# A change to a kernel

A Trainium2 kernel in raw Bass. Each change is traced through the code before it is run; then its result is given, and at the end why.

## The inputs

From the reference program:

~~~python
D_MODEL = 1024
BATCH = 1
SEQ = 2048
DEPTH = 1
EXPAND = 2
D_MIX = EXPAND * D_MODEL
D_CONV = D_MIX // 2
D_GMLP = D_MIX - D_CONV
CONV_GROUPS = 8
CONV_GROUP_DIM = D_CONV // CONV_GROUPS
GMLP_HEADS = 8
GMLP_HEAD_DIM = D_GMLP // GMLP_HEADS
CONV_WIDTH = 31
CONV_HALF = CONV_WIDTH // 2
CHUNK = 128
EPS = 1e-6
D_IN = 3 * D_CONV + 3 * D_GMLP
SPLITS = (D_CONV, 2 * D_CONV, 3 * D_CONV, 3 * D_CONV + D_GMLP, 3 * D_CONV + 2 * D_GMLP)
_first_inputs = first_inputs
_narrow_inputs = first_inputs
D_MIX_2 = D_MODEL
HYENA_WIDTH = D_MIX_2 // 2
POOL_WIDTH = D_MIX_2 - HYENA_WIDTH
HYENA_ORDER = 2
N_DIRECTIONS = 2
SHORT_CONV = 3
FILTER_EMB = 33
FILTER_BANDS = (FILTER_EMB - 1) // 2
FILTER_HIDDEN = 64
FAST_DECAY_PCT = 0.3
SLOW_DECAY_PCT = 1.5
DECAY_TARGET = 1e-2
POOL_WINDOWS = (2, 4, 8, 16)
POOL_GROUP = POOL_WIDTH // len(POOL_WINDOWS)
HYENA_IN = (HYENA_ORDER + 1) * HYENA_WIDTH
PROJ_WIDTH = HYENA_IN + HYENA_WIDTH + 2 * POOL_WIDTH
GRID_W = 64
ATT_HEADS = 8
def setup_inputs(seed=0):
    out = dict(first_inputs(seed))
    for name, value in second_inputs(seed + 1).items():
        if name != "x":
            out[name + "_2"] = value
    for name, value in third_inputs(seed + 2).items():
        if name != "x":
            out[name + "_3"] = value
    return out
def setup_inputs(seed=0):
    import zlib
    import numpy as np
    out = dict(_drawn_inputs(seed))
    spreads = {}
    factors = {'b_out_3': 8.0}
    for name, (base, spread) in spreads.items():
        noise = np.random.default_rng([zlib.crc32(name.encode()), seed]).standard_normal(out[name].shape)
        drawn = base * np.exp(spread * noise) if base else spread * noise
        out[name] = __import__('jax').numpy.asarray(drawn.astype(out[name].dtype))
    for name, factor in factors.items():
        out[name] = (out[name] * factor).astype(out[name].dtype)
    return out
~~~

## The kernel

This version passes the check below. Parts that the changes do not touch are left out, as marked.

~~~python
import math
from contextlib import ExitStack
import numpy as np
import concourse.bass as bass
from concourse import mybir
F32 = mybir.dt.float32
F32R = mybir.dt.float32r
ACT = mybir.ActivationFunctionType
ALU = mybir.AluOpType
AXX = mybir.AxisListType.X
S_LEN = 2048
D = 1024
# ... lines 13 to 20 left out
    def up(self, ev):
        self.n[0] += self.step
        if self.c.counting:
            assert ev not in self.at, ev
            self.at[ev] = self.n[0]
        assert self.at[ev] == self.n[0], ev
        return self.sem, self.step
# ... lines 28 to 34 left out
    def wait_ge(self, sem, value):
        return self
    def then_inc(self, sem, value):
        return self
# ... lines 39 to 45 left out
        self.c, self.banks = c, banks
        self.restart()
        self.bank, self.before = {}, {}
# ... lines 49 to 53 left out
        self.before[key] = self.held.get(b)
# ... lines 55 to 59 left out
def make_context(nc, ctx, A):
# ... lines 61 to 70 left out
    def dsig(name, on=None):
        return sig(name, on, 16)
    c.sig, c.dsig = sig, dsig
# ... lines 74 to 78 left out
    c.banks = Banks(c, c.P)
# ... lines 80 to 111 left out
    c.GD = nc.dram_tensor("g_tiles", (24, 128, S_LEN), F32, kind="Internal").ap()
    c.const_ld, c.const_ms = dsig("const_ld"), sig("const_ms")
    c.by_act, c.by_dve = sig("bank_read_by_act"), sig("bank_read_by_dve")
# ... lines 115 to 123 left out
    return c.by_act[key] if key in c.by_act.at else c.by_dve[key]
def take_bank(e, c, key, banks=None):
    banks = banks or c.banks
    p = banks.take(key)
    before = banks.before[key]
    if before is not None:
        e.wait_ge(*emptied(c, before))
    return p
# ... lines 132 to 184 left out
def out_half(e, c, p, KT, yh, yl, WO, h, before=None):
# ... lines 186 to 256 left out
    L = S_LEN
# ... lines 258 to 320 left out
def b1_layout(c):
    L = c.b1 = K()
    R0, R2, view, take = c.R0, c.R2, c.view, c.take
    param_cols(c)
    L.ss, L.rstd = view("b1_ss", take(16), 16), view("b1_rstd", take(16), 16)
    L.ms, L.cs = view("b1_ms", take(16), 16), view("b1_cs", take(8), 8)
    L.rows = [view(f"b1_x{i}", R0 + 16384 + i * 1024, 1024) for i in range(16)]
    L.wa = view("w_ada", R0, 4, 8, 512)
    L.xt = [view(f"x_t{tb}", o, 8, 512) for tb, o in enumerate((R2 + 10240, R2 + 14336, R0 + 16384, R0 + 24576))]
    L.wg = [view(f"w_gate{q}", R2 + 1024 * q, 8, 128) for q in range(2)]
# ... lines 331 to 333 left out
    L.W = Stream(c, 1, R2, 4, tiles, lambda n: 2 if n > 40 and n % 2 else 1)
    L.srow = view("ada_row", R2 + 8192, 2048)
    L.grow, L.brow = view("gate_row_sb", R2 + 10240, 1024), view("gate_bias", R2 + 11264, 1024)
    L.tmp = view("ht_tmp", R2 + 6144, 4, 512)
    L.junk = view("b1_junk", R2 + 6144, 1024)
    L.praw = view("par_raw", R2 + 8192, 4, 128)
    o = R2 + 10240
    L.AP = [view("conv_in0", o, 2080), view("conv_in1", o + 2080, 2080)]
    L.CV = view("conv_acc", o + 4160, 2048)
    L.sgt = view("b1_sig", o + 6208, 2, 512)
    L.ost = view("b1_ost", o + 7232, 2, 512)
    L.bst = view("v_stats", take(384), 16, 24)
    L.mv, L.rs = view("v_mv", take(32), 16, 2), view("v_rs", take(16), 16)
    L.s2 = view("x1_ss", take(32), 2, 16)
    L.WO = view("wo1", R0, 16, 2048, r=True)
    L.woraw = view("wo1_raw", R2 + 12288, 4, 1024)
    L.LD = view("o1_ld", R2, 4, 1024)
    L.BT, L.wsT = view("sg_bias", R2 + 4096, 8, 128), view("w_s_t", R2 + 5120, 8, 128)
    L.fg, L.gate = view("final_g", R2 + 6144, 1024), view("gate_b", R2 + 7168, 1024)
    p = [R2 + 8192, R2 + 12288]
    L.yh = [view(f"o1_yh{q}", p[q], 2, 1024, r=True) for q in range(2)]
    L.yl = [view(f"o1_yl{q}", p[q] + 2048, 2, 1024, r=True) for q in range(2)]
    L.sq = [view(f"o1_sq{q}", p[q] + 1024, 1024) for q in range(2)]
    L.red = [view(f"o1_red{q}", p[q] + 3072, 256) for q in range(2)]
    L.mu = [view(f"o1_mu{q}", p[q] + 3328, 128) for q in range(2)]
    L.rsd = [view(f"o1_rsd{q}", p[q] + 3456, 128) for q in range(2)]
    L.X, L.CB = view("o1_x", R2 + 16384, 1024), [L.LD[:, 0, :], view("o1_conv", R2 + 17408, 1024)]
    L.T = [view(f"o1_t{q}", p[q], 1024) for q in range(2)] * 8
    L.T[15] = L.CB[1]
    L.sq0 = view("o1_sq_first", p[0] + 2048, 1024)
    L.GR = c.nc.dram_tensor("gate_row", (1024,), F32, kind="Internal").ap()
    L.VR = c.nc.dram_tensor("v_rows", (S_LEN, D), F32, kind="Internal").ap()
    L.slots, n = [], 0
    for ch in range(8):
# ... lines 368 to 381 left out
    L.conv, jobs = {}, []
    for at, s in enumerate(L.slots):
        many = {"glu": 4, "a": 4, "gate": 4, "bg": 2, "u": 2, "v": 6, "conv": 62}.get(s[0], 0)
        L.conv[at], jobs = jobs[:many], jobs[many:]
        if s[0] == "conv":
            jobs = [(s[1], h, j) for h in range(2) for j in range(31)]
    L.conv_rest = jobs
    L.ostr, L.sgr, L.sg_user = {}, {}, {}
# ... lines 390 to 397 left out
    L.ost_at = {n: s for s, n in L.ostr.items()}
    sig, dsig = c.sig, c.dsig
    L.par_zero, L.par_ld, L.par_tr = sig("par_zero"), dsig("par_ld"), sig("par_turned")
    L.x_ld = [dsig(f"x_ld{q}") for q in range(4)]
    L.ost_out = [dsig(f"b1_out{q}", L.x_ld[q]) for q in range(2)]
    L.wa_ld = [dsig(f"w_ada_ld{q}") for q in range(2)]
    L.brow_ld = dsig("gate_bias_ld")
    L.stat, L.scaled = sig("b1_row_stats"), sig("b1_rows_scaled")
    L.ada, L.ms_done = sig("ada_done"), sig("ada_shift_scale")
    L.gate_st = dsig("gate_row_st")
    L.pads = sig("conv_pads")
    L.conv_step = sig("conv_step")
    L.cv_out = [dsig(f"conv_out{h}") for h in range(2)]
    L.ws_ld = [dsig(f"w_scale_ld{q}", s) for q, s in enumerate(L.wa_ld + [L.brow_ld, L.gate_st])]
    L.bn = sig("v_stats_done")
    L.wo_ld = [dsig(f"wo_ld{r}") for r in range(4)]
    L.wo_hi, L.wo_lo_dve, L.wo_lo_pool = sig("wo_hi"), sig("wo_lo_dve"), sig("wo_lo_pool")
    c.wo_ld, c.wo_hi, c.wo_lo_dve, c.wo_lo_pool = L.wo_ld, L.wo_hi, L.wo_lo_dve, L.wo_lo_pool
    L.mv_done, L.o_ld, L.c_ld = sig("v_mean_var"), [dsig(f"o1_ld{q}") for q in range(4)], dsig("o1_const_ld")
    L.o_act, L.o_dve, L.o_pool, L.o_pe = sig("o1_act"), sig("o1_dve"), sig("o1_pool"), sig("o1_pe")
    L.x_in = [dsig(f"x_in{q}", s) for q, s in enumerate(L.cv_out + L.o_ld[2:4])]
    L.cv_ld = [L.o_ld[0], dsig("o1_conv_ld", L.brow_ld)]
    L.xin, L.x1_st = dsig("o1_x_ld"), dsig("x1_st")
def b1_sp(e, c):
    L, A = c.b1, c.A
# ... lines 423 to 434 left out
        for ch, h, j in steps:
# ... lines 436 to 471 left out
    L = c.b1
# ... lines 473 to 480 left out
    L = c.b1
# ... lines 482 to 487 left out
    L = c.b1
    e.dma_start(L.CB[i % 2].rearrange("p (k t) -> p k t", k=8), by_channels(c.Y[0:8], i)).then_inc(*L.cv_ld[i % 2].up(("conv", i)))
def b1_gate_load(e, c, i):
    L = c.b1
    e.dma_start(L.LD[:, 1, :].rearrange("p (k t) -> p k t", k=8), by_channels(c.GD[0:8], i)).then_inc(*L.o_ld[1].up(i))
def b1_v_load(e, c, i):
    L = c.b1
    e.dma_start(L.LD[:, 2, :], L.VR[i * 128:(i + 1) * 128, :]).then_inc(*L.o_ld[2].up(i))
def b1_u_load(e, c, i):
    L = c.b1
    e.dma_start(L.LD[:, 3, :].rearrange("p (k t) -> p k t", k=8), by_channels(c.Y[8:16], i)).then_inc(*L.o_ld[3].up(i))
def b1_out_sp(e, c):
    L = c.b1
# ... lines 501 to 503 left out
    for i in range(16):
# ... lines 505 to 521 left out
        if i:
            e.wait_ge(*L.x1_st[i - 1])
# ... lines 524 to 532 left out
    L = c.b1
    return [c.proj[1, 46, ("v", 14)], c.w_lo[1, 47], c.by_act["v", 46, 3, 14], L.bn[3, 14, 1], L.cv_out[0][7], L.cv_out[1][7],
            L.ost_out[0].end(), L.ost_out[1].end(), L.wo_lo_dve[1, 10], L.wo_lo_pool[1, 11]]
def b1_act(e, c):
    L, A, col = c.b1, c.A, c.col
# ... lines 538 to 585 left out
    for s in L.slots:
# ... lines 587 to 597 left out
        elif s[0] in ("glu", "bg"):
# ... lines 599 to 606 left out
        elif s[0] in ("gate", "v"):
            r = L.ostr[s]
            if s[0] == "gate":
# ... lines 610 to 614 left out
                e.dma_start(c.GD[ch][:, tb * 512:(tb + 1) * 512], L.ost[:, r % 2, :]).then_inc(*L.ost_out[r % 2].up((1, r)))
# ... lines 616 to 636 left out
    L = c.b1
    if r >= 2:
        e.wait_ge(*L.ost_out[r % 2][1, r - 2])
        before = L.ost_at[r - 2]
# ... lines 641 to 643 left out
    L = c.b1
# ... lines 645 to 647 left out
    L, A = c.b1, c.A
# ... lines 649 to 665 left out
    L, q = c.b1, i % 2
# ... lines 667 to 676 left out
    L, q = c.b1, i % 2
# ... lines 678 to 687 left out
def b1_out_act(e, c):
    L, A = c.b1, c.A
# ... lines 690 to 699 left out
    def result(i):
        s, T = L.s2[:, 0, i:i + 1], L.T[i]
        e.wait_ge(*L.o_pool["x", i])
        e.activation(T, L.X, ACT.Square, accum_out=s).then_inc(*L.o_act.up(("xsq", i)))
# ... lines 704 to 706 left out
        e.dma_start(c.X1[i * 128:(i + 1) * 128, :], L.X).then_inc(*L.x1_st.up(i))
        e.activation(T, L.X, ACT.Square, accum_out=L.s2[:, 1, i:i + 1]).then_inc(*L.o_act.up(("x1sq", i)))
# ... lines 709 to 735 left out
    L, col = c.b1, c.col
# ... lines 737 to 784 left out
        for ch, h, j in steps:
# ... lines 786 to 834 left out
    L = c.b1
# ... lines 836 to 838 left out
    L = c.b1
# ... lines 840 to 858 left out
    L, q = c.b1, i % 2
# ... lines 860 to 877 left out
    L, q = c.b1, i % 2
# ... lines 879 to 904 left out
    L = c.b1
# ... lines 906 to 947 left out
    L = c.b1
# ... lines 949 to 991 left out
    L = c.b1
# ... lines 993 to 996 left out
def b1_pe(e, c):
    L = c.b1
    e.wait_ge(*c.const_ld["pair"])
    e.wait_ge(*c.const_ms["zb"])
    p = take_bank(e, c, "par")
# ... lines 1002 to 1005 left out
    def ada(n):
        p = take_bank(e, c, ("ada", n))
# ... lines 1008 to 1011 left out
    def turn(tb):
        e.wait_ge(*L.scaled[4 * tb + 3])
        for k in range(8):
            p = take_bank(e, c, ("ht", 1, 8 * tb + k))
# ... lines 1016 to 1024 left out
    pc = take_bank(e, c, "adac")
# ... lines 1026 to 1035 left out
    for s in L.slots:
        if s[0] in ("glu", "a", "gate", "bg", "u"):
            kind, n, ch, tb = s
            p = take_bank(e, c, s)
            e.wait_ge(*c.w_lo[1, n])
            L.W.cols(e, p, n, tb, pieces(tb) if n == 0 else range(8)).then_inc(*c.proj.up((1, n, tb)))
        elif s[0] == "v":
            kind, n, g, i = s
            p = take_bank(e, c, s)
# ... lines 1045 to 1053 left out
    for i in range(15):
# ... lines 1055 to 1064 left out
        for h in range(2):
            p = take_bank(e, c, ("out", 1, i, h))
# ... lines 1067 to 1072 left out
def b1_last_out(e, c):
    L = c.b1
    yh, yl, WO = L.yh[1], L.yl[1], L.WO
    p = [take_bank(e, c, ("out", 1, 15, h)) for h in range(2)]
# ... lines 1077 to 1094 left out
def b1_gate_row(e, c, q):
    L = c.b1
    p = take_bank(e, c, ("gate", q))
# ... lines 1098 to 1101 left out
def b1_first_pe(e, c, i):
    L = c.b1
    if i == 4:
        e.wait_ge(*L.c_ld["ws"])
        wsr = L.X.rearrange("p (a b) -> p a b", b=128)
        for g in range(2):
            p = take_bank(e, c, ("wsT", g))
# ... lines 1109 to 1111 left out
    elif i == 6:
        for g in range(2):
            p = take_bank(e, c, ("sum", g))
# ... lines 1115 to 1118 left out
def b1_means(e, c, i):
    L = c.b1
    p = take_bank(e, c, ("st", i))
# ... lines 1122 to 1124 left out
    for g in range(2):
        p = take_bank(e, c, ("sp", i, g))
# ... lines 1127 to 1130 left out
def x1_load(e, c, i):
    if i >= 8:
        e.wait_ge(*c.rows_tr[2, 8 * (i // 4 - 2) + 7])
    e.wait_ge(*c.b1.x1_st[i])
    e.dma_start(c.b2.rows[:, i % 8, :], c.X1[i * 128:(i + 1) * 128, :]).then_inc(*c.row_ld[i % 8].up((2, i)))
def x1_scaled(e, c, i):
    L = c.b2
# ... lines 1138 to 1140 left out
def x1_turn(e, c, n):
    L, tb, k = c.b2, n // 8, n % 8
    p = take_bank(e, c, ("ht", 2, n))
# ... lines 1144 to 1158 left out
    L = c.b2 = K()
    R0, R2, view, sig, dsig = c.R0, c.R2, c.view, c.sig, c.dsig
# ... lines 1161 to 1163 left out
    L.W = Stream(c, 2, R2, 3, [(w_in, q * 128) for q in cols], lambda n: 1)
    o = R2 + 8192
    L.rows = view("b2_rows", o, 8, 1024)
# ... lines 1167 to 1228 left out
def o2_signals(c):
# ... lines 1230 to 1232 left out
    L.u_ld, L.z_ld, L.yp_ld = dsig("y2_u_ld", H.u_ld[0]), [dsig(f"y2_z_ld{r}", H.a_ld[r]) for r in range(2)], [dsig(f"y2_p_ld{r}", H.a_ld[2 + r]) for r in range(2)]
    L.pg_ld, L.x_ld = dsig("post_g_ld"), [dsig("o2_x_ld0", B.xin), dsig("o2_x_ld1")]
    L.x2_st = [dsig(f"x2_st{r}", H.b_ld[r]) for r in range(2)]
    c.more_banks += [L.hb, L.tb, L.sb]
def b1_done(c):
    L = c.b1
    return [L.o_pe["out", 15, 1], L.o_act["rstd2", 1], L.o_dve["x1", 15], L.o_pool["x", 15], L.x1_st[15]]
# ... lines 1240 to 1249 left out
def b2_sp(e, c):
    L, A = c.b2, c.A
    for s in L.slots:
# ... lines 1253 to 1263 left out
        elif s[0] == "zh":
# ... lines 1265 to 1267 left out
            e.dma_start(c.GD[q][:, tb * 512:(tb + 1) * 512], L.ost[:, r % 4, :]).then_inc(*c.ost_out[r % 4].up((2, r)))
# ... lines 1269 to 1277 left out
        elif s[0] == "turn":
            n = s[1]
            e.wait_ge(*c.by_act["turn", n, 3])
            e.dma_start(c.GD[8 + n], L.ST).then_inc(*L.st_out.up(n))
# ... lines 1282 to 1297 left out
def b2_act(e, c):
    L, B = c.b2, c.b1
    for s in L.slots:
# ... lines 1301 to 1316 left out
        elif s[0] in ("zp", "zh"):
# ... lines 1318 to 1322 left out
            elif r == 0:
                e.wait_ge(*B.x1_st[15])
# ... lines 1325 to 1331 left out
        elif s[0] == "p":
# ... lines 1333 to 1340 left out
            if q == 11 and tb == 1:
                e.wait_ge(*c.hy.ld.end())
                e.wait_ge(*L.taps[10, 2])
                hy_decay(e, c, 0, range(4))
            if q == 11 and tb == 3:
                hy_decay(e, c, 0, range(4, 8))
# ... lines 1347 to 1355 left out
        elif s[0] == "turn":
# ... lines 1357 to 1359 left out
            for jg in range(4):
                e.wait_ge(*L.turned[n, jg] if jg < 3 else L.turned[n])
                e.activation(L.ST[:, 512 * jg:512 * jg + 512], c.banks["turn", n, jg][:, :], ACT.Copy).then_inc(*c.by_act.up(("turn", n, jg)))
# ... lines 1363 to 1455 left out
            for n in L.W.todo[s[1]]:
                if n >= 2:
                    L.W.low(e, n)
        elif s[0] == "short":
            e.wait_ge(*L.mixed[3, 3])
            e.wait_ge(*L.pool_step[3, "end"])
            for r in range(28, 32):
                e.wait_ge(*c.ost_out[r % 4][2, r])
            e.memset(L.WF[:, :, :], 0.0).then_inc(*L.zero.up(0))
            for q in range(2):
                for h, (a, b) in enumerate(((0, 1), (2049, 2052))):
                    e.memset(L.B[q][:, a:b], 0.0).then_inc(*L.pads.up(("short", 2 * q + h)))
def b2_pe(e, c):
    L = c.b2
    def pieces(tb):
        for k in range(8):
            e.wait_ge(*c.by_dve["ht", 2, 8 * tb + k])
            yield k
    for s in L.slots:
        if s[0] in ("u", "zh", "p", "zp"):
            kind, n, g, tb = s
            if n == 0 and tb:
                for i in range(8 * tb, 8 * tb + 8):
                    x1_turn(e, c, i)
            p = take_bank(e, c, s)
            e.wait_ge(*c.w_lo[2, n])
            L.W.cols(e, p, n, tb, range(8) if n else pieces(tb)).then_inc(*c.proj.up((2, n, tb)))
            if kind == "zp":
                p = take_bank(e, c, ("pw", g, tb))
                e.wait_ge(*L.pw_ld[0])
                e.wait_ge(*L.pool_step[g, "end"])
                e.matmul(p[:, :], L.pw[:, g, :], L.B[g % 2][:, 8 + tb * 512:8 + (tb + 1) * 512], start=True, stop=True) \
                    .then_inc(*L.mixed.up((g, tb)))
        elif s[0] == "mlp":
            u, layer = s[1], s[1] % 3
            p = take_bank(e, c, ("mlp", u))
            if u == 0:
                e.wait_ge(*L.m_ld.end())
            kk = 128 if layer else 66
            e.wait_ge(*(L.mlp_act[u - 1] if layer else L.z_ld0[u // 3]))
            e.matmul(p[:, :], L.WF[0:kk, layer, :], (L.H if layer else L.Z)[0:kk, :], start=True, stop=True).then_inc(*L.mlp_pe.up(u))
        elif s[0] == "turn":
            n = s[1]
            if n == 11:
                hy_filter(e, c, 0)
            tv = L.TT.rearrange("p (n j) -> p n j", j=16)
            for jg in range(4):
                p = take_bank(e, c, ("turn", n, jg))
                e.wait_ge(*L.taps[n, 2])
                for jj in range(4):
                    t = e.transpose(p[:, jj * 128:(jj + 1) * 128], tv[:, :, 4 * jg + jj], c.ident)
                t.then_inc(*L.turned.up((n, jg) if jg < 3 else n))
JOBS = [(0, 0), (0, 1), (1, 0), (1, 1), (0, 2), (0, 3), (1, 2), (1, 3)]
def hy_layout(c):
    L = c.hy = K()
    view, sig, dsig = c.view, c.sig, c.dsig
    o = [c.R0]
    def al(n):
        o[0] += n
        return o[0] - n
    L.G = view("hy_g", al(2048), 32, 64)
    L.KT, L.AK = view("hy_kt", al(4096), 32, 128), view("hy_ak", al(4096), 32, 128)
    L.KR, L.KI = view("hy_kr", al(4096), 32, 128), view("hy_ki", al(4096), 32, 128)
    L.AD, L.DD, L.T2 = view("hy_ad", al(4096), 32, 128), view("hy_dd", al(4096), 32, 128), view("hy_t2", al(4096), 32, 128)
    L.WX = view("hy_wx", al(4096), 32, 128)
    high = [view(f"hy_dec{4 + q}", al(512), 512) for q in range(4)]
    L.WI = view("hy_wi", al(4096), 32, 128)
    L.WP, L.DEC = view("hy_wp", al(1024), 2, 512), [view(f"hy_dec{q}", al(512), 512) for q in range(2)]
    L.U, L.GT = view("hy_u", al(4096), 2, 2048), view("hy_gate", al(2048), 2048)
    al(64)
    L.rate = view("hy_rate", c.base, 512)
    L.WK, L.WA, L.WAI = view("hy_wk", al(128), 128), view("hy_wa", al(256), 2, 128), view("hy_wai", al(256), 2, 128)
    L.dr, L.time = view("hy_d", al(256), 2, 128), view("hy_time", al(32), 32)
    L.DEC += [view(f"hy_dec{2 + q}", al(512), 512) for q in range(2)] + high
    L.SH = [c.nc.dram_tensor(f"sh{i}", (32, 128, 128), F32, kind="Internal").ap() for i in range(3)]
    L.gen_ld, L.ld, L.wx_ld, L.wi_ld = dsig("hy_gen_ld", c.b2.m_ld), dsig("hy_const_ld", c.b1.wa_ld[0]), dsig("hy_big_ld"), dsig("hy_wi_ld", c.b1.c_ld)
    L.dr_ld, L.dr_add, L.dec = dsig("hy_d_ld"), sig("hy_d_added"), sig("hy_decay")
    B = c.b1
    L.k_st, L.k_ld = dsig("k_shuffle_st", B.x_ld[0]), [dsig(f"k_shuffle_ld{g}", B.o_ld[g]) for g in range(4)]
    L.a_st, L.a_ld = dsig("a_shuffle_st", B.x_ld[1]), [dsig(f"a_shuffle_ld{g}") for g in range(4)]
    L.b_st, L.b_ld = dsig("b_shuffle_st", B.x_ld[2]), [dsig(f"b_shuffle_ld{g}") for g in range(4)]
    L.b_st2 = dsig("b_shuffle_st_sp", L.ld)
    L.kfix = sig("k_fixed")
    L.u_ld, L.g_ld, L.y_st = [dsig(f"hy_u_ld{r}") for r in range(2)], dsig("hy_gate_ld"), [dsig("hy_y_st0", B.x_ld[3]), dsig("hy_y_st1", B.x1_st)]
    L.pe, L.kr, L.prod = sig("hy_pe"), sig("hy_k_copies"), sig("hy_product")
def flat(v):
    return v.rearrange("p a b -> p (a b)")
def hy_phases(f):
    f("kgen", 0)
    f("da", 0)
    f("kspec", 0)
# ... lines 1547 to 1560 stand in the diff
    L, A, P = c.hy, c.A, c.b2
    if tb == 0:
        e.wait_ge(*P.g_st[3])
        for n, (dst, src) in enumerate([(L.WK, A["k_wk"]), (flat(L.WA), A["k_wa"]), (flat(L.WAI), A["k_wai"]), (L.rate, A["k_rate"]), (L.time, A["k_time"])]):
            e.dma_start(dst, src).then_inc(*L.ld.up(n))
    elif tb == 1:
        e.wait_ge(*P.taps[10, 2])
        for h in range(2):
            e.dma_start(L.WP[64 * h:64 * h + 64, :, :], A["filt_w_out_2"][0].rearrange("k (o d n) -> k o d n", o=2, d=2)[:, :, h, :]) \
                .then_inc(*L.gen_ld.up(("wp", h)))
        e.wait_ge(*c.proj[2, 23, 0])
        e.dma_start(flat(L.G[:, :, :]), P.GG).then_inc(*L.gen_ld.up("g"))
# ... lines 1573 to 1579 stand in the diff
    cs = slice(JOBS[i][1] * 128, (JOBS[i][1] + 1) * 128)
    for g in groups:
        if i:
            e.wait_ge(*c.by_dve["kg", i - 1, g])
        for j in range(4):
            t = e.activation(L.DEC[g][:, j * 128:(j + 1) * 128], L.rate[:, cs], ACT.Exp, scale=L.time[:, 4 * g + j:4 * g + j + 1])
        t.then_inc(*L.dec.up((i, g)))
def hy_d_row(e, c, i):
    L = c.hy
    od, ch = JOBS[i]
    if i >= 2:
        e.wait_ge(*L.dr_add[i - 2])
    e.dma_start(L.dr[0:1, i % 2, :], c.A["hyena_d_2"][0, od:od + 1, ch * 128:(ch + 1) * 128]).then_inc(*L.dr_ld.up(i))
def hy_big_load(e, c, inverse):
    L, A = c.hy, c.A
    if not inverse:
        e.wait_ge(*c.proj[2, 23, 3])
        e.wait_ge(*c.w_lo[2, 23])
        e.dma_start(flat(L.WX[:, :, :]), A["k_wx"]).then_inc(*L.wx_ld.up(0))
    else:
        e.dma_start(flat(L.WI[:, :, :]), A["k_wi"]).then_inc(*L.wi_ld.up(0))
def hy_sp(e, c):
    L, A = c.hy, c.A
    def u_load(i):
        hy_u_load(e, c, i)
    def b_store(i):
        if i:
            for g in range(4):
                e.wait_ge(*L.b_ld[g][i - 1])
        for g in range(2, 4):
            e.wait_ge(*c.by_act["bi", i, 2 * g + 1])
            hy_b_store(e, c, i, g, L.b_st2)
    def k_load(i):
        e.wait_ge(*L.pe["wk", i, 7])
        e.wait_ge(*L.k_st[i, 3])
        for g in range(4):
            e.dma_start(L.KT[:, 8 * g:8 * g + 8, :], L.SH[0][8 * g:8 * g + 8, :, :].rearrange("b q n -> q b n")) \
                .then_inc(*L.k_ld[g].up(i))
    def d_load(i):
        if i:
            e.wait_ge(*L.pe["binv", i - 1, 7])
        e.wait_ge(*L.a_st[i, 3])
        for g in range(4):
            e.dma_start(L.DD[:, 8 * g:8 * g + 8, :], L.SH[1][8 * g:8 * g + 8, :, :].rearrange("b q n -> q b n")) \
                .then_inc(*L.a_ld[g].up(i))
    u_load(1)
    k_load(0)
    d_load(0)
# ... lines 1628 to 1655 stand in the diff
    L = c.hy
    e.dma_start(L.SH[2][8 * g:8 * g + 8, :, :].rearrange("b q n -> q b n"), L.AK[:, 8 * g:8 * g + 8, :]).then_inc(*done.up((i, g)))
def hy_b_stored(e, c, i):
    L = c.hy
    e.wait_ge(*L.b_st[i, 1])
    e.wait_ge(*L.b_st2[i, 3])
def hy_act(e, c):
    L, A = c.hy, c.A
    def d_row(i):
        hy_d_row(e, c, i)
    def ak_free(i, name):
        if name == "kgen":
            if i >= 2:
                hy_b_stored(e, c, i - 2)
            elif i == 1:
                e.wait_ge(*L.k_st[0, 3])
        else:
            e.wait_ge(*L.k_st[min(i + 1, 7), 3])
            if i == 7:
                hy_b_stored(e, c, 6)
    def phase(name, i):
        od, ch = JOBS[i]
        cs = slice(ch * 128, (ch + 1) * 128)
        if name == "kgen":
            ak_free(i, "kgen")
            for g in range(8):
                e.wait_ge(*L.pe["wk", i, g])
                e.activation(flat(L.AK[:, 4 * g:4 * g + 4, :]), c.banks["wk", i, g][:, :], ACT.Copy).then_inc(*c.by_act.up(("wk", i, g)))
            rows = L.SH[0].rearrange("b q n -> (b q) n").rearrange("(p m) n -> p m n", m=32)
            if i:
                for g in range(4):
                    e.wait_ge(*L.k_ld[g][i - 1])
            for g in range(4):
                e.wait_ge(*c.by_act["wk", i, 2 * g + 1])
                e.dma_start(rows[:, 8 * g:8 * g + 8, :], L.AK[:, 8 * g:8 * g + 8, :]).then_inc(*L.k_st.up((i, g)))
            if i == 0:
                hy_big_load(e, c, True)
            if i < 7:
                d_row(i + 1)
        elif name == "da":
            if i:
                e.wait_ge(*L.a_st[i - 1, 3])
            rows = L.SH[1].rearrange("b q n -> (b q) n").rearrange("(p m) n -> p m n", m=32)
            for g in range(8):
# ... lines 1700 to 1713 stand in the diff
                if i:
                    e.wait_ge(*L.prod[i - 1, g])
                p, ks = c.banks["ks", i, g], slice(4 * g, 4 * g + 4)
                for h in range(2):
                    hs = slice(64 * h, 64 * h + 64)
                    e.activation(flat(L.KR[hs, ks, :]), p[0:64, :], ACT.Copy).then_inc(*L.kr.up((i, g, "re", h)))
                    done = c.by_act.up(("ks", i, g)) if h else L.kr.up((i, g, "im", h))
                    e.activation(flat(L.KI[hs, ks, :]), p[64:128, :], ACT.Copy, scale=-1.0 if h else 1.0).then_inc(*done)
        elif name == "binv":
            ak_free(i, "binv")
# ... lines 1724 to 1738 stand in the diff
    def phase(name, i):
        od, ch = JOBS[i]
        if name == "kgen":
            if i:
                e.wait_ge(*L.pe["ks", i - 1, 7])
            for g in range(8):
                e.wait_ge(*L.dec[i, g])
                e.wait_ge(*L.pe["kg", i, g])
                e.tensor_tensor(flat(L.KT[:, 4 * g:4 * g + 4, :]), c.banks["kg", i, g][:, :], L.DEC[g], ALU.mult) \
                    .then_inc(*c.by_dve.up(("kg", i, g)))
                if g == 0:
                    e.wait_ge(*c.by_dve["kg", i, 0])
                    e.wait_ge(*L.dr_ld[i])
                    e.tensor_tensor(L.KT[0:1, 0, :], L.KT[0:1, 0, :], L.dr[0:1, i % 2, :], ALU.add).then_inc(*L.dr_add.up(i))
        elif name == "kspec":
            for g in range(0, 8, 2):
                e.wait_ge(*L.pe["ks", i, g])
                if i:
                    e.wait_ge(*L.prod[i - 1, g])
                p, ks = c.banks["ks", i, g], slice(4 * g, 4 * g + 4)
                for h in range(2):
                    hs = slice(64 * h, 64 * h + 64)
                    e.tensor_copy(flat(L.KR[hs, ks, :]), p[0:64, :]).then_inc(*L.kfix.up((i, g, "re", h)))
                    done = c.by_dve.up(("ks", i, g)) if h else L.kfix.up((i, g, "im", h))
                    if h:
                        e.tensor_scalar(flat(L.KI[hs, ks, :]), p[64:128, :], -1.0, None, ALU.mult).then_inc(*done)
                    else:
                        e.tensor_copy(flat(L.KI[hs, ks, :]), p[64:128, :]).then_inc(*done)
            e.wait_ge(*c.by_dve["ks", i, 6])
            e.tensor_copy(L.KR[64:65, 0, :], L.KI[0:1, 0, :]).then_inc(*L.kfix.up((i, 0)))
            e.wait_ge(*L.kfix[i, 0])
            e.memset(L.KI[64:65, 0, :], 0.0).then_inc(*L.kfix.up((i, 1)))
            e.memset(L.KI[0:1, 0, :], 0.0).then_inc(*L.kfix.up((i, 2)))
        elif name == "db":
            e.wait_ge(*L.kfix[i, 2])
            for g in range(8):
                kr, ki = flat(L.KR[:, 4 * g:4 * g + 4, :]), flat(L.KI[:, 4 * g:4 * g + 4, :])
                if g % 2:
                    e.wait_ge(*c.by_act["ks", i, g])
                e.wait_ge(*L.pe["db", i, g])
                p, dd = c.banks["db", i, g], flat(L.DD[:, 4 * g:4 * g + 4, :])
                e.tensor_tensor(kr, p[:, :], kr, ALU.mult).then_inc(*L.kfix.up((i, g, "rr")))
                e.tensor_tensor(dd[64:128, :], p[0:64, :], ki[0:64, :], ALU.mult).then_inc(*L.kfix.up((i, g, "ri")))
                e.tensor_tensor(dd[0:64, :], p[64:128, :], ki[64:128, :], ALU.mult).then_inc(*c.by_dve.up(("db", i, g)))
        elif name == "ainv":
            if i == 7:
                o2_weights_low(e, c)
            e.wait_ge(*L.g_ld[i])
            if od == 0:
                e.wait_ge(*L.pe["da", i, 1, 3])
# ... lines 1789 to 1795 stand in the diff
    def phase(name, i):
        if name == "db":
            for g in range(8):
                e.wait_ge(*c.by_dve["db", i, g])
                e.tensor_tensor(flat(L.DD[:, 4 * g:4 * g + 4, :]), flat(L.KR[:, 4 * g:4 * g + 4, :]), flat(L.DD[:, 4 * g:4 * g + 4, :]),
                                ALU.add).then_inc(*L.prod.up((i, g)))
    hy_phases(phase)
def hy_filter(e, c, i):
    L = c.hy
    od, ch = JOBS[i]
    cs = slice(ch * 128, (ch + 1) * 128)
    e.wait_ge(*L.gen_ld.end())
    for g in range(8):
        p = take_bank(e, c, ("kg", i, g))
        for j in range(4):
            for h in range(2):
                rr = slice(64 * h, 64 * h + 64)
                t = e.matmul(p[rr, j * 128:(j + 1) * 128], L.G[rr, 4 * g + j, :], L.WP[rr, od, cs], start=True, stop=True)
# ... lines 1814 to 1828 stand in the diff
        if name == "kgen":
            if i:
                hy_filter(e, c, i)
            else:
                e.wait_ge(*L.ld.end())
            for g in range(8):
                p = take_bank(e, c, ("wk", i, g))
                e.wait_ge(*(c.by_dve["kg", i, g] if g else L.dr_add[i]))
                e.matmul(p[:, :], L.WK, flat(L.KT[:, 4 * g:4 * g + 4, :]), start=True, stop=True).then_inc(*L.pe.up(("wk", i, g)))
        elif name == "kspec":
            for g in range(8):
                p = take_bank(e, c, ("ks", i, g))
                e.wait_ge(*L.k_ld[g // 2][i])
                if i == 0 and g == 0:
                    e.wait_ge(*L.wx_ld[0])
# ... lines 1844 to 1852 stand in the diff
                e.wait_ge(*L.a_ld[g // 2][i])
                for j in range(4):
# ... lines 1855 to 1865 stand in the diff
                e.wait_ge(*L.prod[i, g])
                if i == 0 and g == 0:
                    e.wait_ge(*L.wi_ld[0])
                for j in range(4):
                    bk = 4 * g + j
                    t = e.matmul(p[:, j * 128:(j + 1) * 128], L.WI[:, bk, :], L.DD[:, bk, :], start=True, stop=True)
                t.then_inc(*L.pe.up(("binv", i, g)))
        elif name == "ainv":
            for g in range(4):
                e.wait_ge(*L.b_ld[g][i])
            for jg in range(4):
                p = take_bank(e, c, ("ai", i, jg))
                for e_ in range(2):
                    n2 = 16 * e_ + 4 * jg
                    t = e.matmul(p[:, :], L.WAI[:, e_, :], flat(L.T2[:, n2:n2 + 4, :]), start=e_ == 0, stop=e_ == 1)
                t.then_inc(*L.pe.up(("ainv", i, jg)))
    hy_phases(phase)
def o2_weights(e, c, k):
    L = c.b2
    e.dma_start(L.woraw[k][:, 1024:2048], c.A["w_out_2"][0][k * 128:(k + 1) * 128, :]).then_inc(*L.wo_ld[k].up(k))
def o2_early_loads(e, c):
    L, H = c.b2, c.hy
    e.wait_ge(*H.pe["ks", 7, 7])
    for k in range(3):
        o2_weights(e, c, k)
    e.wait_ge(*H.a_st[7, 3])
    for q in range(2):
        e.wait_ge(*H.y_st[q].end())
        e.dma_start(L.UT[0][:, q, :], c.GD[4 + q]).then_inc(*L.u_ld.up(q))
def o2_more_loads(e, c):
    L, H = c.b2, c.hy
    e.wait_ge(*H.pe["db", 7, 7])
    for k in range(3, 6):
        o2_weights(e, c, k)
def o2_last_loads(e, c):
    L, H = c.b2, c.hy
    e.wait_ge(*H.prod[7, 7])
    for k in range(6, 8):
        o2_weights(e, c, k)
    for q in range(2):
        e.dma_start(L.ZT[0][:, q, :], c.GD[q]).then_inc(*L.z_ld[0].up(q))
def o2_weights_low(e, c):
    L = c.b2
    for k in range(8):
        e.wait_ge(*c.wo_hi[2, k])
        e.scalar_tensor_tensor(L.WO[k][:, 1024:2048], L.woraw[k][:, 1024:2048], o2_gain(c, k), L.WO[k][:, 0:1024], ALU.mult, ALU.subtract) \
            .then_inc(*c.wo_lo_dve.up((2, k)))
def o2_gain(c, k):
    return c.col(("norm_h_g_2", "norm_p_g_2")[k // 4])[:, k % 4:k % 4 + 1]
def tile_rows(X, i):
    return X.rearrange("(n j) d -> j n d", j=16)[i]
def o2_sp(e, c):
    L, H, A = c.b2, c.hy, c.A
    e.wait_ge(*H.pe["binv", 7, 7])
    hy_b_stored(e, c, 7)
    for r in range(2):
        for q in range(2):
            e.dma_start(L.YP[r][:, q, :], c.Y[4 + 2 * r + q]).then_inc(*L.yp_ld[r].up(q))
    for q in range(2):
        e.dma_start(L.ZT[1][:, q, :], c.GD[2 + q]).then_inc(*L.z_ld[1].up(q))
    e.wait_ge(*c.by_dve["ai", 7, 3])
    e.dma_start(L.pg, A["post_norm_g_2"][0, :].partition_broadcast(128)).then_inc(*L.pg_ld.up(0))
    def x_ld(i):
        if i >= 2:
            e.wait_ge(*L.x2_st[i % 2][i - 2])
        e.dma_start(L.X[:, i % 2, :], tile_rows(c.X1, i)).then_inc(*L.x_ld[i % 2].up(i))
    for i in range(2):
        x_ld(i)
    for i in range(16):
        e.wait_ge(*L.o_pool[i])
        e.dma_start(tile_rows(c.X2, i), L.X[:, i % 2, :]).then_inc(*L.x2_st[i % 2].up(i))
        if i + 2 < 16:
            x_ld(i + 2)
        if i == 13:
            e.wait_ge(*L.o_pe["turn", 15])
            e.wait_ge(*c.by_dve["turn2", 15])
            for n in range(2):
                w3_load(e, c, n)
def o2_act(e, c):
    L = c.b2
# ... lines 1946 to 1948 left out
    def pooled(i, part):
        b = i % 2
        if part == "hi":
            if i < 1:
                for r in range(2):
                    e.wait_ge(*L.yp_ld[r][1])
                e.wait_ge(*c.by_dve["ai", 7, 3])
# ... lines 1956 to 1959 left out
        for r in range(2):
            y = L.YP[r].rearrange("p k (n j) -> p j k n", j=16)[:, i, :, :]
            hs = slice(512 + 256 * r, 768 + 256 * r)
            to = L.yh[b] if part == "hi" else L.sq
            e.activation(to[:, hs].rearrange("p (k n) -> p k n", k=2), y, ACT.Copy if part == "hi" else ACT.Square).then_inc(*L.o_act.up((part, i, 1 + r)))
# ... lines 1965 to 2007 left out
def o2_dve(e, c):
# ... lines 2009 to 2065 left out
    e.wait_ge(*L.u_ld[1])
# ... lines 2067 to 2086 left out
def o2_pool(e, c):
    L = c.b2
    for i in range(16):
        X = L.X[:, i % 2, :]
        e.wait_ge(*L.x_ld[i % 2][i])
# ... lines 2092 to 2096 left out
def o2_pe(e, c):
    L = c.b2
    def turn(i):
        p = take_bank(e, c, ("turn2", i), L.tb)
# ... lines 2101 to 2103 left out
    def sums(i):
        p = take_bank(e, c, ("sum2", i), L.sb)
# ... lines 2106 to 2109 left out
    e.wait_ge(*L.u_ld[1])
    e.wait_ge(*c.by_dve["ai", 7, 3])
    turn(0)
    for i in range(16):
# ... lines 2114 to 2117 left out
        for h in range(2):
            pair = take_bank(e, c, ("out2", i, h), L.hb)
# ... lines 2120 to 2139 left out
def b3_layout(c):
# ... lines 2141 to 2183 left out
    def dram(name, *shape):
        return c.nc.dram_tensor(name, shape, F32, kind="Internal").ap()
# ... lines 2186 to 2206 left out
    L.vis_ld, L.v_ld = [dsig(f"att_ld{i}", H.b_ld[i]) for i in range(2)], [dsig(f"att_v_ld{i}", H.k_ld[i]) for i in range(2)]
    L.sg_ld, L.y_st = [dsig(f"att_gate_ld{i}", H.b_ld[2 + i]) for i in range(2)], [dsig(f"att_y_st{i}", s) for i, s in enumerate((c.b2.pg_ld, c.b2.x_ld[1]))]
    L.a_pe, L.a_act, L.a_dve, L.b_pe, L.b_dve = sig("att_pe"), sig("att_act"), sig("att_dve"), sig("bias_flipped"), sig("bias_masked")
    L.ch_ld = [dsig(f"chain_ld{i}", s) for i, s in enumerate(L.ost_st + [L.row_ld[1]] + H.a_ld + H.u_ld)]
    L.ry_st = [dsig(f"rec_y_st{i}", s) for i, s in enumerate(H.k_ld[2:4] + [H.g_ld, c.ost_out[3]])]
    L.ch_pe, L.ch_dve, L.fin_a, L.fin_p, L.fin_d = sig("chain_pe"), sig("chain_dve"), sig("fin_act"), sig("fin_pe"), sig("fin_dve")
    L.wo_ld, L.wo_hi, L.wo_lo = [dsig(f"wo3_ld{i}", L.w_ld[i]) for i in range(4)], sig("wo3_hi"), sig("wo3_lo")
    L.c3_ld, L.y_ld, L.x_ld = dsig("o3_const_ld", B1.wa_ld[1]), [dsig(f"o3_y_ld{i}") for i in range(2)] + [dsig("o3_y_ld2", L.row_ld[0])], [dsig(f"o3_x_ld{i}") for i in range(3)]
# ... lines 2215 to 2217 left out
def b3_order(L):
# ... lines 2219 to 2367 left out
    for i in range(16):
# ... lines 2369 to 2371 left out
        after(s - 1 if i > 2 else s - 3, "x_ld", i)
# ... lines 2373 to 2381 left out
    rank = {"split": 0, "log": 1, "div": 2, "el": 3, "sg": 4, "att_o": 1.5,
            "ld": 0, "val": 1, "turn": 2, "qk": 3, "bias": 4, "out": 0.3, "state": 0.4, "prod": 3.5, "y_ld": 7, "ch_o": 8, "sq": 8.2, "o_root": 8.4, "chain": 9, "o_sum": 9.5, "o": 10, "o_end": 11, "y_split": 12, "o_norm": 13, "fin": 19, "o_st": 24, "x_ld": 25, "ch_ld": 26, "values": 27}
# ... lines 2384 to 2450 left out
def b3_sp(e, c):
# ... lines 2452 to 2458 left out
    def put(u):
# ... lines 2460 to 2467 left out
        else:
            e.wait_ge(*(c.by_act if kind in ("ag", "rg") else c.by_dve)[u])
            e.dma_start(c.GD[{"aq": 0, "ak": 4, "ag": 8, "rg": 16}[kind] + i][:, sl], ost).then_inc(*sem.up(r))
# ... lines 2471 to 2473 left out
    def visit(v):
# ... lines 2475 to 2489 left out
        e.dma_start(L.AK[:, s, 0:4 * ng, :], c.GD[4 + pr][:, 256 * g0:256 * (g1 + 1)].rearrange("p (r x) -> p r x", x=64)).then_inc(*L.vis_ld[s].up((v, "k")))
        for tb in sorted({a // 2 for a in groups}):
            stored((tb, "aq", pr))
        for h in range(2):
            e.dma_start(L.QB[s][64 * h:64 * h + 64, 0:nu, 64 * h:64 * h + 64],
                        c.GD[pr][64 * h:64 * h + 64, 256 * groups[0]:256 * (groups[-1] + 1)].rearrange("p (u q) -> p u q", q=64)) \
# ... lines 2496 to 2535 left out
    for s in L.order:
# ... lines 2537 to 2553 left out
        elif k == "sg":
# ... lines 2555 to 2560 left out
            e.dma_start(L.SG[:, w % 2, :], c.GD[8 + pr][:, 256 * a:256 * a + 256]).then_inc(*L.sg_ld[w % 2].up(w))
        elif k == "att_o":
# ... lines 2563 to 2565 left out
            e.dma_start(c.Y[L.visits[v][0]][:, 256 * a:256 * a + 256], L.YS[:, w % 2, :]).then_inc(*L.y_st[w % 2].up(w))
# ... lines 2567 to 2587 left out
        elif k == "ch_ld":
# ... lines 2589 to 2595 left out
            elif n == 4:
                for q in L.y_st:
# ... lines 2598 to 2600 left out
            for m, (name, src) in enumerate((("q", L.QED[hd]), ("kv", L.KVD[hd]), ("o", L.OD[hd]), ("gate", c.GD[16 + hd]))):
# ... lines 2602 to 2615 left out
        elif k == "y_ld":
# ... lines 2617 to 2629 left out
            for w in att_needed(L, it):
                e.wait_ge(*L.y_st[w % 2][w])
            e.dma_start(L.Y2raw[b][:, 1024:2048].rearrange("p (k t) -> p k t", k=8), c.Y[0:8, :, it * 128:(it + 1) * 128].rearrange("k p t -> p k t")) \
                .then_inc(*L.y_ld[b].up(i))
        elif k == "x_ld":
# ... lines 2635 to 2637 left out
            e.dma_start(L.XO[:, i % 3, :], c.X2[it * 128:(it + 1) * 128, :]).then_inc(*L.x_ld[i % 3].up(i))
# ... lines 2639 to 2789 left out
def b3_dve(e, c):
# ... lines 2791 to 2858 left out
    def element(n):
# ... lines 2860 to 2878 left out
        to = L.QE[:, qs, :] if d else L.KE[:, s, :]
        e.tensor_tensor(v3(to, 128), v3(w, 128), end, op).then_inc(*L.r_dve.up((n, "dif", "l")))
# ... lines 2881 to 2887 left out
    def state(n):
        tb, hd, d, h = L.units[n]
        e.wait_ge(*L.r_pe[n, "kv"])
        for j in range(2):
            at = 4 * tb + 2 * h + j
            u = L.rb["kv", n][:, 256 + j * 128:256 + (j + 1) * 128]
            to, now = L.SS[:, 3 * hd + (at + 1) % 3, :], L.SS[:, 3 * hd + at % 3, :]
            done = c.by_dve.up(("kv", n)) if j else L.r_dve.up((n, "s"))
            if at == 0:
                e.tensor_copy(to, u).then_inc(*done)
            else:
# ... lines 2899 to 2902 left out
                e.scalar_tensor_tensor(to, now, L.dec[:, n % 4, j:j + 1], u, ALU.mult, ALU.add).then_inc(*done)
# ... lines 2904 to 2914 left out
    for s in L.order:
# ... lines 2916 to 2974 left out
        elif k == "att_o":
# ... lines 2976 to 2980 left out
            if w >= 2:
                e.wait_ge(*L.y_st[w % 2][w - 2])
            to = "p (r j q) -> p r j q"
            e.tensor_tensor(L.YS[:, w % 2, :].rearrange(to, r=4, j=4), c.P[4][:, 256 * (w % 2):256 * (w % 2) + 256].rearrange("p (j r q) -> p r j q", j=4, r=4),
                            L.SG[:, w % 2, :].rearrange(to, r=4, j=4), ALU.mult).then_inc(*c.by_dve.up(("att_o", w)))
# ... lines 2986 to 3037 left out
def chain_state(e, c, n, tb, hd):
# ... lines 3039 to 3044 left out
    for m in range(4):
        j, k = 3 - m, 4 * (n // 4) + m
        to, now, kv = chain_slot(L, hd, k + 1), chain_slot(L, hd, k), L.CB[chain_buffer(n)][:, 1, (3 - m) * 128:(4 - m) * 128]
        if k == 0:
            e.tensor_copy(to, kv).then_inc(*L.ch_dve.up((n, 1)))
        else:
            e.wait_ge(*state_in(L, n, m))
            e.scalar_tensor_tensor(to, now, L.decb[:, 4 * tb + hd, j:j + 1], kv, ALU.mult, ALU.add).then_inc(*L.ch_dve.up((n, (m + 1) % 4)))
# ... lines 3053 to 3057 left out
def b3_pool(e, c):
# ... lines 3059 to 3067 left out
    for s in L.order:
# ... lines 3069 to 3085 left out
        elif k == "x_ld":
            i = s[1]
            e.wait_ge(*L.x_ld[i % 3][i])
# ... lines 3089 to 3091 left out
def b3_pe(e, c):
    L = c.b3
    def turn_x(i):
        for g in range(2):
            p = take_bank(e, c, ("x", i, g), L.xb if i < 4 else L.pb)
# ... lines 3097 to 3100 left out
    def unit(u):
        n, tb = u[1:3]
        p = take_bank(e, c, u, L.pb)
# ... lines 3104 to 3122 left out
    def products(n):
        s = n % 2
        both = take_bank(e, c, ("prod", n), L.ra)
# ... lines 3126 to 3146 left out
        p = take_bank(e, c, ("kv", n), L.rb)
# ... lines 3148 to 3162 left out
    def outputs(n):
        tb, hd, d, h = L.units[n]
        b = 4 * tb + hd
        if d == 0 and h == 0:
            p = take_bank(e, c, ("o", b), L.ob)
# ... lines 3168 to 3173 left out
        for j in range(2):
            at, ps, js = 4 * tb + 2 * h + j, slice((2 * h + j) * 128, (2 * h + j + 1) * 128), slice(j * 128, (j + 1) * 128)
            if d == 0 and at:
                e.wait_ge(*(L.r_dve[n, "s"] if j else c.by_dve["kv", n - 1 if h else n - 15]))
                e.matmul(p[:, ps], L.SS[:, 3 * hd + at % 3, :], L.QE[:, n % 4, js], start=False, stop=False)
            t = e.matmul(p[:, ps], L.VH[:, 2 * h + j, hd * 128:(hd + 1) * 128], L.AT[:, n % 2, js], start=False, stop=False)
# ... lines 3180 to 3198 left out
    for s in L.order:
# ... lines 3200 to 3210 left out
        elif k == "bias":
# ... lines 3212 to 3214 left out
            for pat in range(3):
                p = take_bank(e, c, ("flip", pr, pat), L.ab)
                e.matmul(p[:, 0:384], L.flip, L.BT[:, pr % 2, 384 * pat:384 * pat + 384], start=True, stop=True).then_inc(*L.b_pe.up((pr, pat)))
        elif k == "qk":
# ... lines 3219 to 3222 left out
            p = take_bank(e, c, ("qk", m), L.ab)
# ... lines 3224 to 3227 left out
        elif k == "turn":
            m = s[1]
            p = take_bank(e, c, ("turn", m), L.ab)
# ... lines 3231 to 3236 left out
        elif k == "chain":
            n = s[1]
            hd = n % 4
            p = take_bank(e, c, ("chain", n), L.cb)
# ... lines 3241 to 3251 left out
        elif k == "fin":
            n = s[1]
            p = take_bank(e, c, ("fin", n), L.fb)
# ... lines 3255 to 3259 left out
        elif k == "o":
# ... lines 3261 to 3266 left out
            p, y = take_bank(e, c, ("out", 3, i, h), L.pb), L.Y2[y_buffer(i)]
# ... lines 3268 to 3362 left out
~~~

## The check

Each version is built for the chip and then run in the instruction-level simulator with its race detector on. The run must end, and the outputs must be finite and agree with the reference within bounds. A version can fail by a data race, a semaphore race, a deadlock, NaN or inf, wrong values, a read of memory that it has not written, or a refusal by the build. The simulator fills memory that was never written with NaN and refuses most reads of bytes that still belong to an earlier tile.

## Change 1, to the kernel above

~~~diff
--- before.py
+++ after.py
@@ -1547,14 +1547,14 @@
     f("kgen", 1)
     for i in range(8):
         f("db", i)
+        if 0 < i < 7:
+            f("ainv", i - 1)
+        f("binv", i)
         if i < 7:
             f("da", i + 1)
-        f("binv", i)
-        if i < 7:
             f("kspec", i + 1)
         if i < 6:
             f("kgen", i + 2)
-            f("ainv", i)
     f("ainv", 6)
     f("ainv", 7)
 def hy_first_loads(e, c, tb):
@@ -1573,7 +1573,7 @@
 def hy_u_load(e, c, i):
     L = c.hy
     if i >= 2:
-        e.wait_ge(*L.y_st[JOBS[i - 2][1] % 2][i - 2])
+        e.wait_ge(*L.pe["da", i - 2, 1, 3])
     e.dma_start(L.U[:, i % 2, :], c.GD[8 + JOBS[i][1]]).then_inc(*L.u_ld[i % 2].up(i))
 def hy_decay(e, c, i, groups):
     L = c.hy
@@ -1628,28 +1628,33 @@
     k_load(1)
     for i in range(8):
         od, ch = JOBS[i]
+        if 0 < i < 7:
+            k_load(i + 1)
+        if i in (2, 3):
+            u_load(i + 2)
         if i == 7:
             o2_more_loads(e, c)
-            b_store(7)
+        if 0 < i < 7:
+            e.wait_ge(*c.by_dve["ai", i - 1, 3])
+        if i in (3, 4):
+            e.dma_start(c.GD[4 + i - 3], L.GT).then_inc(*L.y_st[i - 3].up(i - 1))
+        b_store(i)
+        if i == 7:
             o2_last_loads(e, c)
-        if i:
-            e.wait_ge(*c.by_dve["ai", i - 1, 3])
-        else:
+            e.wait_ge(*c.by_dve["ai", 6, 3])
+        if i in (3, 4):
+            e.wait_ge(*L.y_st[i - 3][i - 1])
+        elif i == 0:
             e.wait_ge(*c.b2.st_out[11])
         e.dma_start(L.GT[:, :], c.GD[8 + 4 * (od + 1) + ch]).then_inc(*L.g_ld.up(i))
-        if 1 <= i < 7 and JOBS[i + 1][0] == 0:
-            u_load(i + 1)
-        if i < 7:
-            b_store(i)
-            d_load(i + 1)
         if i:
             e.wait_ge(*L.pe["ainv", i - 1, 3])
         hy_b_stored(e, c, i)
         rows = L.SH[2].rearrange("b q n -> (b q) n").rearrange("(p m) n -> p m n", m=32)
         for g in range(4):
             e.dma_start(L.T2[:, 8 * g:8 * g + 8, :], rows[:, 8 * g:8 * g + 8, :]).then_inc(*L.b_ld[g].up(i))
-        if i < 6:
-            k_load(i + 2)
+        if i < 7:
+            d_load(i + 1)
         if i == 6:
             o2_early_loads(e, c)
 def hy_b_store(e, c, i, g, done):
@@ -1700,14 +1705,14 @@
                 n2 = 4 * g
                 e.wait_ge(*L.pe["da", i, g // 4, g % 4])
                 e.activation(flat(L.AD[:, n2:n2 + 4, :]), c.banks["da", i, g // 4, g % 4][:, :], ACT.Copy).then_inc(*c.by_act.up(("da", i, g // 4, g % 4)))
-                if i < 7:
-                    hy_decay(e, c, i + 1, [g])
                 if g % 2:
                     if i and g == 1:
                         for r in range(4):
                             e.wait_ge(*L.a_ld[r][i - 1])
                     e.wait_ge(*c.by_act["da", i, g // 4, g % 4])
                     e.dma_start(rows[:, n2 - 4:n2 + 4, :], L.AD[:, n2 - 4:n2 + 4, :]).then_inc(*L.a_st.up((i, g // 2)))
+            if i == 0:
+                hy_decay(e, c, 1, range(8))
         elif name == "kspec":
             for g in range(1, 8, 2):
                 e.wait_ge(*L.pe["ks", i, g])
@@ -1724,15 +1729,14 @@
             for g in range(8):
                 e.wait_ge(*L.pe["binv", i, g])
                 e.activation(flat(L.AK[:, 4 * g:4 * g + 4, :]), c.banks["bi", i, g][:, :], ACT.Copy).then_inc(*c.by_act.up(("bi", i, g)))
-            if i:
-                for g in range(4):
-                    e.wait_ge(*L.b_ld[g][i - 1])
-            for g in range(2):
-                e.wait_ge(*c.by_act["bi", i, 2 * g + 1])
-                hy_b_store(e, c, i, g, L.b_st)
-        elif name == "ainv" and od == 1 and ch < 2:
-            e.wait_ge(*c.by_dve["ai", i, 3])
-            e.dma_start(c.GD[4 + ch], L.U[:, i % 2, :]).then_inc(*L.y_st[ch % 2].up(i))
+                if i and g == 1:
+                    for r in range(4):
+                        e.wait_ge(*L.b_ld[r][i - 1])
+                if g in (1, 3):
+                    e.wait_ge(*c.by_act["bi", i, g])
+                    hy_b_store(e, c, i, g // 2, L.b_st)
+        elif name == "db" and i < 6:
+            hy_decay(e, c, i + 2, range(8))
     hy_phases(phase)
 def hy_dve(e, c):
     L = c.hy
@@ -1789,7 +1793,8 @@
             for jg in range(4):
                 js = slice(jg * 512, (jg + 1) * 512)
                 e.wait_ge(*L.pe["ainv", i, jg])
-                e.tensor_tensor(L.U[:, i % 2, js], c.banks["ai", i, jg][:, :], L.GT[:, js], ALU.mult).then_inc(*c.by_dve.up(("ai", i, jg)))
+                to = L.GT if i in (2, 3) else L.U[:, i % 2, :]
+                e.tensor_tensor(to[:, js], c.banks["ai", i, jg][:, :], L.GT[:, js], ALU.mult).then_inc(*c.by_dve.up(("ai", i, jg)))
     hy_phases(phase)
 def hy_pool(e, c):
     L = c.hy
@@ -1814,15 +1819,6 @@
         t.then_inc(*L.pe.up(("kg", i, g)))
 def hy_pe(e, c):
     L = c.hy
-    def first(i, g):
-        e_, jg = g // 4, g % 4
-        if g == 0:
-            if JOBS[i][0] == 0:
-                e.wait_ge(*L.u_ld[i % 2][i])
-            else:
-                e.wait_ge(*c.by_dve["ai", i - 2, 3])
-        p = take_bank(e, c, ("da", i, e_, jg))
-        e.matmul(p[:, :], L.WA[:, e_, :], L.U[:, i % 2, jg * 512:(jg + 1) * 512], start=True, stop=True).then_inc(*L.pe.up(("da", i, e_, jg)))
     def phase(name, i):
         od, ch = JOBS[i]
         cs = slice(ch * 128, (ch + 1) * 128)
@@ -1844,9 +1840,16 @@
                 for j in range(4):
                     t = e.matmul(p[:, j * 128:(j + 1) * 128], L.WX[:, 4 * g + j, :], L.KT[:, 4 * g + j, :], start=True, stop=True)
                 t.then_inc(*L.pe.up(("ks", i, g)))
-        elif name == "da" and i == 0:
-            for g in range(8):
-                first(0, g)
+        elif name == "da":
+            if od == 0:
+                e.wait_ge(*L.u_ld[i % 2][i])
+            else:
+                e.wait_ge(*c.by_dve["ai", i - 2, 3])
+            for e_ in range(2):
+                for jg in range(4):
+                    p = take_bank(e, c, ("da", i, e_, jg))
+                    e.matmul(p[:, :], L.WA[:, e_, :], L.U[:, i % 2, jg * 512:(jg + 1) * 512], start=True, stop=True) \
+                        .then_inc(*L.pe.up(("da", i, e_, jg)))
         elif name == "db":
             for g in range(8):
                 p = take_bank(e, c, ("db", i, g))
@@ -1855,11 +1858,6 @@
                     bk = 4 * g + j
                     t = e.matmul(p[:, j * 128:(j + 1) * 128], L.WX[:, bk, :], L.DD[:, bk, :], start=True, stop=True)
                 t.then_inc(*L.pe.up(("db", i, g)))
-                if i < 7 and g >= 2:
-                    first(i + 1, g - 2)
-            if i < 7:
-                first(i + 1, 6)
-                first(i + 1, 7)
         elif name == "binv":
             for g in range(8):
                 p = take_bank(e, c, ("bi", i, g))
~~~

### Trace

1. Hunks in order.
 - `hy_phases`: `ainv(i-1)` now follows `db(i)` for i=1..6. `binv(i)` comes before `da(i+1)`, then `kspec(i+1)` and `kgen(i+2)`. This shifts the PSUM bank sequence.
 - `hy_u_load`: waits on PE `da` of i-2 instead of `y_st`. Touches `U[i%2]`.
 - `hy_sp`: moves `k_load`, `u_load`, `b_store`, `d_load`. New SP stores `GT` to `GD[4]`, `GD[5]` incrementing `y_st[0]`, `y_st[1]`.
 - ACT `da`: decay is taken out of the loop. `hy_decay(1)` follows `da(0)`.
 - ACT `binv`: stores are interleaved with copies. The ACT store of `U` is gone, and decay i+2 moves to `db(i)`.
 - DVE `ainv`: jobs 2 and 3 write `GT` in place.
 - PE: `first` is gone and `da` is a plain phase.

2. Phase order. The prefix holds kgen 0, da 0, kspec 0, kgen 1. Trip 0 is db0, binv0, da1, kspec1, kgen2. Trip 1 is db1, ainv0, binv1, da2, kspec2, kgen3. Trip 6 is db6, ainv5, binv6, da7, kspec7. Trip 7 is db7, binv7, then ainv6, ainv7. Each job has every phase once. `da(2)` needs `by_dve["ai", 0, 3]`, which is in trip 1 before it. `da(7)` needs ai 5, which is in trip 6 before it. No forward edge here.

3. SP trip 0: `b_store(0)` needs ACT binv 0; then the GT load and T2 load; `d_load(1)` waits for `pe["binv", 0, 7]` and `a_st[1, 3]`, both from trip 0. Trip 1: `k_load(2)` needs `pe["wk", 2, 7]`, from kgen 2 in trip 0. The wait on ai 0 needs db1, whose `a_ld[1]` was just issued, and PE ainv 0, whose `b_ld[0]` was issued. Middle trip 3: `k_load(4)` and `u_load(5)`, then ai 2, the GT store, `b_store(3)`, the y_st wait, GT load 3, T2, `d_load(4)`. `da(4)` needs `u_ld[0][4]`, issued in SP trip 2. Trip 7: bi 7, prod 7, then ai 6, which needs `b_ld[...][6]` and `g_ld[6]` from SP trip 6. No cycle inside these loops.

4. `U` reuse. `u_load(4)` overwrites `U[0]` after `pe["da", 2, 1, 3]`. That da had waited for ai 0, so both the old writer and the old reader are ordered. ainv 2 no longer touches `U[0]`. `u_load(5)` behaves the same with da 3 and ai 1. ainv 4 writes `U[0]` after the printed `pe["da", i, 1, 3]` wait. ainv 6 waits for a later count of the same `L.pe` than da 6. This closes.

5. `GT` reuse. ainv 2 reads and writes the same elements of `GT`, once `g_ld[2]` has landed. SP waits for `by_dve["ai", 2, 3]`, stores, waits for `y_st[0][2]`, then loads gate 3. Trip 4 repeats it with `y_st[1][3]`. One SBUF and one PSUM input are legal for DVE. The data order closes, given that the counts behind `y_st` mean what they say.

6. Decay. `hy_decay(i+2)` in `db(i)` waits for `by_dve["kg", i+1, g]`. kgen 1 precedes db 0, kgen 6 is in trip 4, and db 5 makes decay 7. Decay 1 is made after da 0, before kgen 1. All eight jobs have a `dec`; `DEC[g]` is not overwritten early.

7. `AK` and `SH[2]`. At g=1 copies 0 and 1 are complete, and the previous T2 load is waited for through four `b_ld` before the first store. At g=3 `hy_b_store` takes blocks 8 to 15, which copies 2 and 3 filled. binv i waits for `k_st[i+1, 3]`, and kgen i+2 waits for `hy_b_stored(i)`. `k_load(i+1)` overwrites `KT` only after PE wk i+1. These close. Bank reuse goes through `emptied`, and every reader follows the phase order.

8. Are the `y_st` counts still right? The printed declaration is `dsig("hy_y_st0", B.x_ld[3]), dsig("hy_y_st1", B.x1_st)`, unchanged. So `y_st[1]` sits on the semaphore of `x1_st`. `up` does `self.n[0] += self.step` and, when counting, `self.at[ev] = self.n[0]`. The one-element list reads as a counter shared by aliased signals; the constructor and `sig` are left out. The number given to an event is then the order in which the builder traces the calls, not the order in time.

9. Who increments that semaphore? `b1_out_act` issues `e.dma_start(c.X1[...], L.X).then_inc(*L.x1_st.up(i))` sixteen times, on ACT. Before the change `y_st[1].up(3)` was on ACT too, later in that stream, so tracing ACT alone gave x1_st 16..256 and y_st[1] 272. After the change `y_st[1].up(3)` is in `hy_sp`, on SP. Printed aliases whose engines show on both sides keep to one queue: `x2_st` on `b_ld`, `yp_ld` on `a_ld`, `ry_st` on `ost_out[3]`. The split `b_st` and `b_st2` have separate signals, the second named `b_shuffle_st_sp`.

10. What order does the trace have? The driver is left out. Phases of different blocks overlap inside one engine's stream: `b2_act` calls `hy_decay`, `b2_pe` calls `hy_filter`, and `b1_done` returns cross-phase waits. That suits one whole-program trace per engine. The functions are laid out SP, ACT, DVE, Pool, PE. If SP is traced whole before ACT, `y_st[1][3]` gets 16 and `x1_st[0]` gets 32, `x1_st[15]` 272.

11. Running with those values: the first X1 store of block 1 raises the semaphore to 16. `b1_out_sp` has `if i: e.wait_ge(*L.x1_st[i - 1])`, so at i=1 SP waits for 32. The other increment is in `hy_sp`, later in the same SP stream, and the second X1 store should need the work SP has yet to feed. SP stops for good. If ACT were traced first, or tracing went phase by phase, the values would stay 16..256 and 272, and this fault would vanish.

12. `y_st[0]` on `x_ld[3]`: no increment of that `x_ld` is printed, so this alias is not decided. A mismatch there would add the same kind of fault.

13. Weighing. Buffer hand-offs and phase order close: the riskiest data access, `GT` in place, is held by the ai wait and the y_st wait. What stays open is the move of a shared-count increment from ACT to SP without a change of its alias. With whole-engine tracing and SP first, that shifts every x1_st value by 16 and stalls block 1's output loop, which is met well before the Hyena code. The hidden driver keeps this uncertain, but a hang is the likeliest failure; a pass remains quite possible.

Verdict before the run: it deadlocks (chance of passing: 46 in 100).

### Result

The version deadlocked.

~~~text
DeadlockException: Deadlock detected!
simulate(): machine quiescent with 24 timeline(s) still parked — deadlock:
  core 0 I-25090: parked on SemWait { wait: SyncWait { sync_type: semaphore, id: 163, ant_name: Some("x1_st"), wait_mode: sem_ge_imm, wait_value: Some(32), wait_reg: None }, receive_overhead_ns: 0 }
  core 0 I-28762: parked on SemWait { wait: SyncWait { sync_type: semaphore, id: 160, ant_name: Some("o1_pool"), wait_mode: sem_ge_imm, wait_value: Some(8), wait_reg: None }, receive_overhead_ns: 8 }
  core 0 I-35915: parked on SemWait { wait: SyncWait { sync_type: semaphore, id: 155, ant_name: Some("o1_ld2"), wait_mode: sem_ge_imm, wait_value: Some(128), wait_reg: None }, receive_overhead_ns: 7 }
[cut]
~~~

## Trying a fix

Step 9 names the fault, and step 11 its numbers. Semaphore 163, `x1_st`, is parked on `Some(32)`, the count that step 11 gives `L.x1_st[0]`, because SP's `y_st[1].up(3)` took 16. An SP-filled semaphore must carry `y_st[1]`. `x_ld[3]` already carries `y_st[0]`, whose wait precedes the second store.

~~~diff
--- before.py
+++ after.py
@@ -1537,5 +1537,5 @@
     L.b_st2 = dsig("b_shuffle_st_sp", L.ld)
     L.kfix = sig("k_fixed")
-    L.u_ld, L.g_ld, L.y_st = [dsig(f"hy_u_ld{r}") for r in range(2)], dsig("hy_gate_ld"), [dsig("hy_y_st0", B.x_ld[3]), dsig("hy_y_st1", B.x1_st)]
+    L.u_ld, L.g_ld, L.y_st = [dsig(f"hy_u_ld{r}") for r in range(2)], dsig("hy_gate_ld"), [dsig("hy_y_st0", B.x_ld[3]), dsig("hy_y_st1", B.x_ld[3])]
     L.pe, L.kr, L.prod = sig("hy_pe"), sig("hy_k_copies"), sig("hy_product")
 def flat(v):
~~~

`x1_st` returns to 16 through 256. On `x_ld[3]` the `GD[4]` store counts first, SP waits for it, and the `GD[5]` store adds 16 later in the same stream. Block 1 got past its early loads in the failing run, so any early fill of `x_ld[3]` likely comes from SP before both stores. The risks are a left-out user of that semaphore and a second fault in the reordered phases, which has not yet run. A pass is more likely than not. Chance of passing: 77 in 100.

The patched version passed the check.

The pass bears out step 11's fault, now cured: `x1_st` no longer carries `y_st[1]`. It also clears step 12's alias, since `y_st[0]` stayed on `x_ld[3]`. The "must" in the text before the patch is too strong: an unshared `dsig` needs no SP-filled partner. That SP fills `x_ld[3]` was a guess at left-out lines. The patch gives up no part of the change and adds no wait; the patched version was not run on a chip.

## Why change 1 failed

The deciding rule is that an event's value is fixed in trace order, over all signals that share a counter. The numbering is printed in `up`; that aliased signals share one counter rests on left-out lines, which the message and the repair support. Before the change both users of the shared semaphore were filled from ACT, the Hyena store later in that stream. A chip would hang as well: the wait value is in the program and nothing earlier supplies it.

The trace in hindsight. The forecast was right. Steps 8 to 11 decided it, and their prediction of the first blocked wait came true. Step 9 overstates one point: it lists `ry_st` on `ost_out[3]` among the aliases whose engines show on both sides, but no increment of `ry_st` is printed. Steps 9 to 11 rested on left-out lines, the driver's tracing order and the constructor behind `sig`; the message and the passing run support them. Step 12's doubt is settled for this check: the patched version keeps `hy_y_st0` on `x_ld[3]` and passes. That run also supports, for the simulator, the closings of steps 2 to 7 on phase order, `U`, `GT`, decay and `AK`.

To carry over. When an increment moves, within a stream or to another engine's, look up whether its signal shares a semaphore with another, and recount every value of that semaphore in the order the builder traces the calls. Then check that the increments each wait counts can all arrive without that wait having passed.
